# Two-layer token mixer with Strassen-Winograd projections, attention and recurrent heads

A Trainium2 kernel in Tile, and a series of changes to it. Each change is traced through the code, then its result is given.

The kernel computes most projections in `proj_S`, which takes weight units two at a time and replaces eight block products by the seven named in `SM`: `HSRC` and `WSUM` give the operand sums, and `MDST` says how each product enters the four output blocks `cc`. Every operand is split into a high and a low float32r part, TensorE accumulates three matmuls per k block in a PSUM tile, and ScalarE copies or VectorE adds that tile into the "ev" tiles `ct[0]` and `ct[1]`. For the first layer, `lead` scales the input in `xs` and `Combos.fill` forms the sums and splits each of the seven activation combinations just before its product; the combination at position i of `SM` lives in slot i of the one-buffer pool `hs`, where slots 5 and 6 first hold `cs` and `xl`. Results are spilled to DRAM and reloaded by the attention, recurrent and pooling heads. Order comes from tracked reads and writes of each tile and from slots, which pass to a new tile only when every access to the old one is done.

## The inputs

The reference program's inputs, by name, type and shape:

~~~text
x: float32 [1, 512, 2048]
mem: float32 [1, 256, 2048]
mix_norm_g: float32 [1, 2048]
w_in: float32 [1, 2048, 6408]
lru_conv_w: float32 [1, 4, 512]
lru_conv_b: float32 [1, 512]
lru_wa: float32 [1, 4, 128, 128]
lru_ba: float32 [1, 512]
lru_wx: float32 [1, 4, 128, 128]
lru_bx: float32 [1, 512]
lru_lambda: float32 [1, 512]
ml_conv_w: float32 [1, 4, 768]
ml_conv_b: float32 [1, 768]
ml_wq: float32 [1, 192, 4, 4]
ml_wk: float32 [1, 192, 4, 4]
ml_wv: float32 [1, 192, 4, 4]
ml_bi: float32 [1, 4]
ml_bf: float32 [1, 4]
ml_norm_g: float32 [1, 768]
w_out: float32 [1, 2048, 2048]
xa_norm_g: float32 [1, 2048]
mem_norm_g: float32 [1, 2048]
xa_wq: float32 [1, 2048, 512]
xa_wkv: float32 [1, 2048, 1024]
xa_wo: float32 [1, 512, 2048]
final_norm_g: float32 [2048]
mem_2: float32 [1, 256, 2048]
g_pre_2: float32 [1, 2048]
g_post_2: float32 [1, 2048]
g_mem_2: float32 [1, 2048]
w_in_2: float32 [1, 2048, 19472]
b_merge_2: float32 [1, 4, 2048]
w_pool_2: float32 [1, 4, 256, 256]
pool_scale_2: float32 [1, 1024]
w_alpha_2: float32 [1, 16, 512]
b_alpha_2: float32 [1, 512]
g_gla_2: float32 [1, 1024]
w_mem_kv_2: float32 [1, 2048, 1024]
w_br_pool_2: float32 [1, 1024, 2048]
w_br_swa_2: float32 [1, 512, 2048]
w_br_gla_2: float32 [1, 1024, 2048]
w_br_mem_2: float32 [1, 512, 2048]
w_out_2: float32 [1, 2048, 2048]
~~~

## The kernel

This version passes the check below. Parts that the changes do not touch are left out, as marked.

~~~python
from contextlib import ExitStack
import concourse.bass as bass
import concourse.tile as tile
from concourse import mybir
from concourse.masks import make_identity
from concourse._compat import with_exitstack
F32 = mybir.dt.float32
F32R = mybir.dt.float32r
I32 = mybir.dt.int32
AF = mybir.ActivationFunctionType
ALU = mybir.AluOpType
AX = mybir.AxisListType
P = 128
T = 512
D = 2048
KD = 16
BIG = 1e30
ML_H = 4
ML_DH = 192
MO_H = 6
SWA_HPG = 4
MO_SLOPES = [2.0 ** (-2.0 * (i + 1)) for i in range(4)] + [2.0 ** (-1.0), 2.0 ** (-3.0)]
SWA_SLOPES = [2.0 ** (-8.0 * (i + 1) / 12.0) for i in range(12)]
ISQ128 = 128.0 ** -0.5
PAR = {}
# ... lines 26 to 32 left out
NPAR = _n
@with_exitstack
def kernel_body(ctx: ExitStack, tc: tile.TileContext, I: dict, out: bass.AP, dbg=None):
    nc = tc.nc
    dbg = dbg or {}
    cst = ctx.enter_context(tc.tile_pool(name="cst", bufs=1))
    wp = ctx.enter_context(tc.tile_pool(name="wp", bufs=2))
    hs = ctx.enter_context(tc.tile_pool(name="hs", bufs=1))
    io = ctx.enter_context(tc.tile_pool(name="io", bufs=2))
    dr = ctx.enter_context(tc.tile_pool(name="dr", bufs=1, space=bass.MemoryType.DRAM))
    lin = ctx.enter_context(tc.tile_pool(name="lin", bufs=3, space=bass.MemoryType.PSUM))
    mx = ctx.enter_context(tc.tile_pool(name="mx", bufs=3, space=bass.MemoryType.PSUM))
    tp = ctx.enter_context(tc.tile_pool(name="tp", bufs=2, space=bass.MemoryType.PSUM))
    LD = nc.sync
    ST = nc.sync
    def mxp():
        return mx.tile([P, T], F32, tag="mx", name="mx")
    def tpp():
        return tp.tile([P, T], F32, tag="tp", name="tp")
    ident = cst.tile([P, P], F32, name="ident")
    make_identity(nc, ident)
    ones = cst.tile([P, P], F32, name="ones")
    nc.vector.memset(ones, 1.0)
    par = cst.tile([P, NPAR], F32, name="par")
    LD.dma_start(par, I["cpar"])
    def pc(name, j=0, n=1):
        o = PAR[name][0] + j
        return par[:, o:o + n]
    hpar = cst.tile([P, 96], F32, name="hpar")
    HPO = {}
# ... lines 63 to 68 left out
    gg = cst.tile([P, KD], F32, name="gg")
    nc.vector.tensor_tensor(gg, pc("fin_g", 0, KD), pc("pre_g", 0, KD), op=ALU.mult)
    def hc(name, j):
        return hpar[:, HPO[name] + j:HPO[name] + j + 1]
    dm = cst.tile([P, T], F32, name="dm")
    nc.gpsimd.iota(dm, pattern=[[1, T]], base=-384, channel_multiplier=-1, allow_small_or_imprecise_dtypes=True)
    dw = cst.tile([P, 256], F32, name="dw")
# ... lines 76 to 79 left out
    d32 = cst.tile([P, P], F32, name="d32")
# ... lines 81 to 84 left out
    def reset_mask(pool, tag, parts, chunk, bufs=1):
        t = pool.tile([P, T], F32, tag=tag, name=f"r{chunk}", bufs=bufs)[:parts]
        nc.gpsimd.memset(t, 1.0)
        nc.gpsimd.memset(t.rearrange("p (a b) -> p a b", b=chunk)[:, :, 0:1], 0.0)
        return t
    def split_tiles():
        return (wp.tile([P, 1024], F32R, tag="whi", name="whi", bufs=2),
                wp.tile([P, 1024], F32R, tag="wlo", name="wlo", bufs=2))
    def split_w(src, n):
        hi, lo = split_tiles()
        split_to(hi[:, :n], lo[:, :n], src)
        return hi, lo
    def load_w(src):
        raw = wp.tile([P, 2048], F32, tag="raw", name="raw", bufs=3)
        LD.dma_start(raw[:, :src.shape[1]], src)
        return raw
    def split_to(hi, lo, src):
        nc.scalar.copy(hi, src)
        nc.vector.tensor_tensor(lo, src, hi.bitcast(F32), op=ALU.subtract)
    class Plain:
        def __init__(self, tiles, per=4):
            self.t, self.per = tiles, per
        def hi(self, kt):
            return self.t[kt // self.per][:, 0, kt % self.per]
        def lo(self, kt):
            return self.t[kt // self.per][:, 1, kt % self.per]
    def slot(i, shape, dt=F32, name="sl"):
        return hs.tile(shape, dt, tag=f"s{i}", name=f"{name}{i}")
    def plain(slots):
        return Plain([slot(i, [P, 2, 4, T], F32R, "h") if isinstance(i, int) else i for i in slots])
    def mm3(ps, whi, wlo, H, kt, first, last):
        nc.tensor.matmul(ps, whi, H.hi(kt), start=first, stop=False)
        nc.tensor.matmul(ps, whi, H.lo(kt), start=False, stop=False)
        nc.tensor.matmul(ps, wlo, H.hi(kt), start=False, stop=last)
    def linp():
        return lin.tile([P, T], F32, tag="lin", name="lin")
    def proj_T(units, nk, H, evac):
        ct = 0
        ps = None
        for u in units:
            raw = load_w(u)
# ... lines 126 to 135 left out
                        ct += 1
    def proj_K(units, H, k0, nk, evac):
        for ct in range(units.shape[0]):
            raw = load_w(units[ct])
            ps = linp()
            i = 0
            while i < nk:
                n = min(nk - i, (nk + 1) // 2 if nk > 8 else nk)
                whi, wlo = split_w(raw[:, i * P:(i + n) * P], n * P)
                for b in range(n):
                    s = slice(b * P, (b + 1) * P)
                    mm3(ps, whi[:, s], wlo[:, s], H, k0 + i + b, i + b == 0, i + b == nk - 1)
                i += n
            evac(ct, ps)
    SM = ("a", "b", "s2", "s1", "s4", "s3", "d")
    HSRC = {"s1": ("c", "d", ALU.add), "s2": ("s1", "a", ALU.subtract), "s3": ("a", "c", ALU.subtract),
            "s4": ("b", "s2", ALU.subtract)}
    WSRC = {"a": "11", "b": "21", "s2": "t2", "s3": "t3", "s1": "t1", "s4": "22", "d": "t4"}
    WSUM = {"t1": ("12", "11"), "t2": ("22", "t1"), "t3": ("22", "12"), "t4": ("21", "t2")}
    MDST = {"a": (("11", None), ("21", None)), "b": (("11", "11"),), "s2": (("21", "21"),), "s1": (("22", "21"),),
            "s4": (("12", "22"),), "s3": (("21", "21"), ("22", "22")), "d": (("21", "21"),)}
    class Combos:
        def __init__(self):
            self.t = {m: slot(i, [P, 2, 8, 256], F32R, "c") for i, m in enumerate(SM)}
        def fill(self, part, m):
            for v in ("s1", "s2") if m == "s2" else (m,):
                if v in HSRC and (v, m) != ("s1", "s1"):
                    x, y, op = HSRC[v]
                    for kg in range(2):
                        eng = nc.gpsimd if kg else nc.vector
                        eng.tensor_tensor(part[v][kg], part[x][kg], part[y][kg], op=op)
            for kg in range(2):
                ks = slice(4 * kg, 4 * kg + 4)
                split_to(self.t[m][:, 0, ks], self.t[m][:, 1, ks], part[m][kg])
        def put(self, k, h1, h2, buf):
            part = {"a": h1[:, :256], "c": h1[:, 256:], "b": h2[:, :256], "d": h2[:, 256:]}
            for m, (x, y, op) in HSRC.items():
                part[m] = buf()
                nc.gpsimd.tensor_tensor(part[m], part[x], part[y], op=op)
            return [(self.t[m][:, 0, k], self.t[m][:, 1, k], part[m]) for m in SM]
        @staticmethod
        def scale(xs, g, rb, kgs):
            for kg in kgs:
                for j in range(4):
                    x, gc = xs[kg][:, j], g(4 * kg + j)
                    if j % 2:
                        nc.vector.scalar_tensor_tensor(x, x, gc, rb, op0=ALU.mult, op1=ALU.mult)
                    else:
                        nc.scalar.activation(x, x, AF.Copy, scale=gc)
                        eng = nc.gpsimd if j else nc.vector
                        eng.tensor_tensor(x, x, rb, op=ALU.mult)
    def proj_S(units, C, fns, lead=None):
        for pr in range(0, len(units), 2):
            r1, r2 = load_w(units[pr]), load_w(units[pr + 1])
            part = {"11": r1[:, :1024], "21": r1[:, 1024:], "12": r2[:, :1024], "22": r2[:, 1024:]}
            ct = [ev_tile() for _ in range(2)]
            cc = {f"{t + 1}{j + 1}": fns[pr + j].half(ct[j], t) for j in range(2) for t in range(2)}
            f1, f2 = fns[pr].src, fns[pr + 1].src
            for m in SM:
                if lead:
                    lead(m)
                v = WSRC[m]
                for nm in ("t1", "t2") if m == "s2" else (v,):
                    if nm in WSUM and nm not in part:
                        x, y = WSUM[nm]
                        part[nm] = part[y] if nm == "t4" else wp.tile([P, 1024], F32, tag="ws", name="ws")
                        nc.gpsimd.tensor_tensor(part[nm], part[x], part[y], op=ALU.subtract)
                whi, wlo = split_w(part[v], 1024)
                ps = linp()[:, :256]
                h = C.t[m]
                for k in range(8):
                    s = slice(k * P, (k + 1) * P)
                    nc.tensor.matmul(ps, whi[:, s], h[:, 0, k], start=(k == 0), stop=False)
                    nc.tensor.matmul(ps, whi[:, s], h[:, 1, k], start=False, stop=False)
                    nc.tensor.matmul(ps, wlo[:, s], h[:, 0, k], start=False, stop=(k == 7))
                for o, x in MDST[m]:
                    p = f1(ps) if o in ("11", "21") else f2(ps)
                    if x is None:
                        nc.scalar.copy(cc[o], p)
                    else:
                        nc.vector.tensor_tensor(cc[o], cc[x], p, op=ALU.add)
            for j in range(2):
                fns[pr + j].finish(ct[j])
    def narrow(raw, n, C, scratch):
        def pack(src, i):
            t = scratch(i, [P, 8, 2 * n], F32R)
            split_to(t[:, :, :n], t[:, :, n:], src)
            return t
# ... lines 224 to 227 left out
        ps = linp()
        for t, terms in enumerate((((p1, "a"), (p2, "b")), ((p1, "s1"), (p3, "d")))):
            i = 0
            for pk, m in terms:
# ... lines 232 to 237 left out
    def sub(units, a, b):
        return [units[i] for i in range(a, b)]
    scr = {}
    def spill(name, src, view=None):
        d = dr.tile([src.shape[0], T], F32, tag=name, name=name)
        scr[name] = d
        ST.dma_start(d, src)
        if name in dbg:
            nc.gpsimd.dma_start(dbg[name], src)
    def ev_tile():
        return io.tile([P, T], F32, tag="ev", name="ev", bufs=4)
    flip = [0]
    def copy_any(dst, src):
        flip[0] ^= 1
        if flip[0]:
            nc.scalar.copy(dst, src)
        else:
            nc.vector.tensor_copy(dst, src)
    rr = None
    def rescale(t):
        if rr is not None:
            nc.vector.tensor_tensor(t, t, rr, op=ALU.mult)
    def rescale_perm(t, perm):
        if rr is not None:
            tv = t if perm is None else t.rearrange("p (c l) -> p c l", c=perm)
            rv = rr if perm is None else rr.rearrange("p (l c) -> p c l", c=perm)
            nc.vector.tensor_tensor(tv, tv, rv, op=ALU.mult)
    class Raw:
        def __init__(self, name, perm=None):
            self.name, self.perm = name, perm
        def half(self, t, i):
            if self.perm is None:
                return t[:, i * 256:(i + 1) * 256]
            n = 256 // self.perm
            return t.rearrange("p (c l) -> p c l", c=self.perm)[:, :, i * n:(i + 1) * n]
        def src(self, ps):
            return ps if self.perm is None else ps.rearrange("p (l c) -> p c l", c=self.perm)
        def finish(self, t):
            rescale_perm(t, self.perm)
            spill(self.name, t)
    class Silu2(Raw):
        def finish(self, t):
            rescale(t)
            th = io.tile([P, T], F32, tag="th", name="th")
            nc.scalar.activation(th, t, AF.Tanh, scale=0.5)
            nc.vector.scalar_tensor_tensor(t, th, 1.0, t, op0=ALU.add, op1=ALU.mult)
            spill(self.name, t)
    class Tanh(Raw):
        def __init__(self, name, bias):
            super().__init__(name)
            self.bias = bias
        def finish(self, t):
            rescale(t)
            nc.scalar.activation(t, t, AF.Tanh, scale=0.5, bias=self.bias)
            spill(self.name, t)
    def ld_stage(src, n=T):
        t = io.tile([P, T], F32, tag="st", name="st")
        LD.dma_start(t[:, :n], src)
        return t
    def ld_mix(src, parts=P):
        t = mp.tile([P, T], F32, tag="mst", name="mst", bufs=2)[:parts]
        LD.dma_start(t, src)
        return t
    def y_tile():
        return mp.tile([P, T], F32, tag="yo", name="yo", bufs=2)
    class Sq:
        def __init__(self, pool, n=T, tag="acc", bufs=2, eng=None):
            self.n, self.c, self.late = n, 0, None
            self.eng = [eng] if eng else [nc.vector, nc.gpsimd]
            self.a = [pool.tile([P, T], F32, tag=tag, name="acc", bufs=bufs)[:, :n] for _ in self.eng]
        def flush(self):
            if self.late:
                k, q = self.late
                self.eng[k].tensor_tensor(self.a[k], self.a[k], q, op=ALU.add)
                self.late = None
        def add(self, src, scale=1.0, eng=None, late=False):
            self.flush()
            k = self.c % len(self.eng)
            if self.c < len(self.eng):
                nc.scalar.activation(self.a[k], src, AF.Square, scale=scale)
            else:
                q = io.tile([P, T], F32, tag="th", name="sq")[:, :self.n]
                if eng:
                    eng.tensor_tensor(q, src, src, op=ALU.mult)
                else:
                    nc.scalar.activation(q, src, AF.Square, scale=scale)
# ... lines 324 to 327 left out
        def mean_sq(self, dst_ps, col):
            self.flush()
            m = len(self.a)
            for i in range(self.n // P):
                for k in range(m):
                    nc.tensor.matmul(dst_ps[:, col + i:col + i + 1], self.a[k][:, i * P:(i + 1) * P], ones[:, 0:1],
                                     start=(k == 0), stop=(k == m - 1))
    def rsqrt(r, x, t, n, scale, bias):
        nc.vector.tensor_scalar(t, x, scale, bias, op0=ALU.mult, op1=ALU.add)
        nc.scalar.activation(r, t, AF.Sqrt)
        nc.vector.reciprocal(r, r)
        nc.vector.scalar_tensor_tensor(t, t, -0.5, r, op0=ALU.mult, op1=ALU.mult)
        nc.vector.tensor_tensor(t, t, r, op=ALU.mult)
        nc.vector.scalar_tensor_tensor(r, t, 1.5, r, op0=ALU.add, op1=ALU.mult)
    def rstd_of(ms_ps, col, nt):
        r = io.tile([P, 8], F32, tag="rst", name="rst", bufs=4)
        rsqrt(r[:, 4:4 + nt], ms_ps[:, col:col + nt], r[:, :nt], nt, 1.0 / D, 1e-6)
        return r[:, 4:4 + nt]
    def bcast_cols(cols, nt, pool, tag, bufs=1):
        pb = mxp()
        for i in range(nt):
            dg = io.tile([P, P], F32, tag="dg", name="dg", bufs=2)
            nc.vector.tensor_scalar_mul(dg, ident, cols[:, i:i + 1])
            nc.tensor.matmul(pb[:, i * P:(i + 1) * P], ones, dg, start=True, stop=True)
        rb = pool.tile([P, nt * P], F32, tag=tag, name="rb", bufs=bufs)
        nc.scalar.copy(rb, pb[:, :nt * P])
        return rb
    def load_H(H, names):
        for kt, nm in enumerate(names):
            s = ld_stage(scr[nm])
            split_to(H.hi(kt), H.lo(kt), s)
    class MemKV:
        def __init__(self, src, g, wk_units, wv_units, pre):
            self.src, self.g, self.units, self.pre = src, g, (wk_units, wv_units), pre
            self.d = [dr.tile([P, 1024], F32, tag=f"{pre}{k}", name=f"{pre}{k}") for k in range(2)]
        def unit(self, kind, u, pv, buf):
            if kind == 0 and u == 0:
                self.sq = Sq(io, 256, "ev", 4)
            mraw = load_w(self.src[:, 4 * u:4 * u + 4].rearrange("p a b -> p (a b)"))
            raw = load_w(self.units[kind][u])
            for hf in range(2):
                ab = []
                for b in range(2):
# ... lines 371 to 373 left out
                    mhi, mlo = t[:, 0], t[:, 1]
                    ab.append((mhi, mlo))
                    nc.scalar.activation(mhi, x, AF.Copy, scale=gc)
                    nc.vector.scalar_tensor_tensor(mlo, x, gc, mhi.bitcast(F32), op0=ALU.mult, op1=ALU.subtract)
# ... lines 378 to 388 left out
        def finish(self, kind, pv):
            if kind == 0:
                ms = tpp()
                self.sq.mean_sq(ms, 0)
                self.rs = cst.tile([P, 2], F32, tag="mrs", name="mrs")
                nc.vector.tensor_copy(self.rs, rstd_of(ms, 0, 2))
            d = self.d[kind]
            for r in range(2):
                t = io.tile([P, T], F32, tag="th", name="kvt")
                nc.scalar.activation(t, pv[r], AF.Copy, scale=self.rs[:, r:r + 1])
                if kind == 0:
                    pt = tpp()
                    for h in range(4):
                        nc.tensor.transpose(pt[:, h * P:(h + 1) * P], t[:, h * P:(h + 1) * P], ident)
                    nc.scalar.copy(t, pt)
                    ST.dma_start(d.rearrange("p (h b) -> p h b", h=4)[:, :, r * P:(r + 1) * P], t.rearrange("p (h b) -> p h b", h=4))
                else:
                    ST.dma_start(d[:, r * T:(r + 1) * T], t)
        def part(self, kind, buf, ps=linp):
            pv = [ps() for _ in range(2)]
            for u in range(4):
                self.unit(kind, u, pv, buf)
            self.finish(kind, pv)
    def ld_kv(pool, kv):
        kT = pool.tile([P, 4, 256], F32, tag="x4a", name="akT")
        LD.dma_start(kT.rearrange("p a b -> p (a b)"), kv[0])
        vN = [ld_stage(kv[1][:, r * T:(r + 1) * T]) for r in range(2)]
        return kT, vN
    S0 = ExitStack()
    kp_ = S0.enter_context(tc.tile_pool(name="kp0", bufs=1))
    xs = [kp_.tile([P, 4, T], F32, name=f"xc{i}") for i in range(2)]
    xl = slot(6, [P, 8, T], name="xl")
    xs += [xl[:, 0:4], xl[:, 4:8]]
    cs = slot(5, [P, 4, 4, 256], name="cs")
    halves = lambda c, t: [xs[c + i][:, :, t * 256:(t + 1) * 256] for i in range(2)]
    part = {"a": halves(0, 0), "c": halves(0, 1), "b": halves(2, 0), "d": halves(2, 1), "s1": [cs[:, 0], cs[:, 1]],
            "s2": [cs[:, 2], cs[:, 3]], "s3": halves(0, 0), "s4": [cs[:, 2], cs[:, 3]]}
    sq = Sq(io, T, "ev", 4)
    for i in range(8):
        j = 2 * (i % 2)
        LD.dma_start(xs[i // 2][:, j:j + 2], I["xT"][:, 2 * i:2 * i + 2])
        for k in range(2):
            sq.add(xs[i // 2][:, j + k], eng=nc.vector if i % 2 and k else None)
    ms = tpp()
    sq.mean_sq(ms, 0)
    rb = bcast_cols(rstd_of(ms, 0, 4), 4, io, "ev", 4)
    C = Combos()
    def lead(m):
        if m in ("a", "b"):
            C.scale(xs, lambda kt: pc("mix_g", kt), rb, (0, 1) if m == "a" else (2, 3))
        if m == "d":
            for i in range(2):
                dc = xs[i][:, :, 256:]
                (nc.gpsimd.tensor_copy if i else nc.scalar.copy)(dc, part["d"][i])
            part["d"] = halves(0, 1)
        C.fill(part, m)
    mkv = MemKV(I["memT"], "mem_g", I["xa_wk"], I["xa_wv"], "xkv")
    mkv.part(0, lambda i, dt: kp_.tile([P, T], dt, tag="kv", name="kv"))
    wl1 = I["w_in"]
    proj_S(sub(wl1, 0, 2), C, [Raw("mo_q0"), Raw("mo_k0")], lead)
    S0.close()
    PA = ExitStack()
    mp = PA.enter_context(tc.tile_pool(name="mp", bufs=1))
    def log1p_exp_neg_abs(u, a, z):
        nc.vector.scalar_tensor_tensor(a, z, -1.0, z, op0=ALU.mult, op1=ALU.max)
        nc.scalar.activation(a, a, AF.Exp, scale=-1.0)
        nc.vector.tensor_scalar_add(u, a, 1.0)
        nc.vector.scalar_tensor_tensor(a, u, -1.0, a, op0=ALU.add, op1=ALU.subtract)
        nc.scalar.activation(u, u, AF.Ln)
        nc.vector.tensor_tensor(u, u, a, op=ALU.subtract)
    XW = T + 3
    def mtile(tag, shape=None, name=None, bufs=1):
        return mp.tile(shape or [P, XW], F32, tag=tag, name=name or tag, bufs=bufs)
    def mlstm_gates():
        row = lambda tag: mtile(tag)[0:4, :T]
        ig, z, lf, b, e, tmp = (row(t) for t in ("oq", "ok", "ovN", "opT", "osc0", "osc1"))
        M = cst.tile([P, T], F32, tag="rr", name="mM")[0:4]
        gb = mp.tile([4, 2], F32, name="gb")
# ... lines 467 to 477 left out
        mprev = mp.tile([4, 8], F32, name="mprev")
# ... lines 479 to 492 left out
        for c in range(4):
            s = slice(c * P, (c + 1) * P)
            for q, src in enumerate((e, sint, emm, wt)):
                if q == 3 and c == 3:
                    continue
                nc.tensor.transpose(ct[:, (c * 4 + q) * 4:(c * 4 + q) * 4 + 4], src[:, s], ident[0:4, 0:4])
        col = mp.tile([P, 4, 4, 4], F32, name="mcol")
        colf = col.rearrange("p c q h -> p (c q h)")
        nc.vector.tensor_copy(colf[:, 0:60], ct[:, 0:60])
        wk = mp.tile([P, 3, 4], F32, name="mwk")
        nc.vector.tensor_scalar_mul(wk, col[:, 0:3, 3, :], float(ML_DH) ** -0.5)
        so = tpp()
        sd = mp.tile([4, 3, 4], F32, name="msd")
# ... lines 506 to 508 left out
        sold = mp.tile([P, 3, 4], F32, name="msold")
        nc.vector.tensor_copy(sold.rearrange("p c h -> p (c h)"), so[:, 0:12])
        return dict(col=col, wk=wk, sold=sold, M=M)
    def to_N(src, dst):
        pt = tpp()
        for c in range(4):
            nc.tensor.transpose(pt[:, c * P:(c + 1) * P], src[:, c * P:(c + 1) * P], ident)
        nc.scalar.copy(dst, pt)
        return dst.rearrange("p (a b) -> p a b", a=4)
    def moba_head(h):
# ... lines 519 to 523 left out
        for i in range(4):
# ... lines 525 to 529 left out
            m = mp.tile([P, 4], F32, tag="om", name="om", bufs=2)
# ... lines 531 to 538 left out
            pT = mtile("opT")
            nc.scalar.copy(pT[:, :n], pt[:, :n])
            for j in range(i + 1):
                nc.tensor.matmul(po[:, i * P:(i + 1) * P], vN[:, j], pT[:, j * P:(j + 1) * P], start=(j == 0), stop=(j == i))
# ... lines 543 to 546 left out
    for h in range(MO_H):
        f = [Raw(f"mo_q{h}"), Raw(f"mo_k{h}"), Raw(f"mo_v{h}"), Silu2(f"mo_z{h}")]
        i = 0 if h else 2
        proj_S(sub(wl1, 4 * h + i, 4 * h + 4), C, f[i:])
        if h:
            moba_head(h - 1)
        else:
            graw = mtile("ok", [P, KD, 8])
            LD.dma_start(graw, I["w_if"])
            gps = narrow(graw, 8, C, lambda i, sh, dt: mp.tile(sh, dt, tag=("osc0", "osc1", "opT", "ovN", "oq")[i], name="nw"))
# ... lines 557 to 559 left out
            G = mlstm_gates()
    proj_S(sub(wl1, 24, 32), C, [Raw(f"lru_x{j}") for j in range(4)] + [Silu2(f"lru_z{j}") for j in range(4)])
    moba_head(MO_H - 1)
    lc = mp.tile([P, 3, 4], F32, name="lc")
# ... lines 564 to 606 left out
    for g in range(4):
        lru_tile(g)
    proj_S(sub(wl1, 32, 50), C, [Raw(f"ml_u{j}") for j in range(6)] + [Raw(f"ml_o{j}") for j in range(6)]
           + [Silu2(f"ml_z{j}") for j in range(6)])
    bdm = mtile("bdm", [P, P])
    nc.gpsimd.memset(bdm, 1.0)
# ... lines 613 to 617 left out
    bw = mp.tile([P, 3, 6, 4], F32, name="bw")
# ... lines 619 to 622 left out
    def mlstm_pair(p, G):
        col, wk, sold, M = G["col"], G["wk"], G["sold"], G["M"]
        X = slot(4, [P, 4096], name="mX")
        Y = slot(5, [P, 4096], name="mY")
        Z = slot(6, [P, 4096], name="mZ")
# ... lines 628 to 647 left out
        for j in range(3):
# ... lines 649 to 668 left out
            if j < 2:
                nc.scalar.copy(vN[:, :, j, 0:128], pv)
            else:
                for hh in range(2):
                    nc.scalar.copy(vN[:, :, hh, 128:192], pv[:, :, hh * 64:(hh + 1) * 64])
            kp = tpp()
            for c in range(3):
# ... lines 676 to 691 left out
        for hh in range(2):
# ... lines 693 to 695 left out
            sel = mp.tile([4, P], F32, tag="msel", name="msel")
# ... lines 697 to 707 left out
            nc.vector.scalar_tensor_tensor(dtf, sp, float(ML_DH) ** -0.5, dtf, op0=ALU.mult, op1=ALU.mult)
            Cp = None
            for c in range(4):
                s = slice(c * P, (c + 1) * P)
# ... lines 712 to 758 left out
    H = plain([0, 1, 2, 3])
    def take(names, k0):
        for i, nm in enumerate(names):
            t = ld_stage(scr[nm])
            split_to(H.hi(k0 + i), H.lo(k0 + i), t)
    take([f"y_lru{j}" for j in range(4)] + [f"y_mo{j}" for j in range(6)], 0)
    def ev_x1a(ct, ps):
        s = ld_stage(I["xT"][:, ct])
        t = ev_tile()
        nc.vector.tensor_tensor(t, ps, s, op=ALU.add)
        spill(f"x1a_{ct}", t)
    proj_K(I["w_out_a"], H, 0, 10, ev_x1a)
    mkv.part(1, lambda i, dt: mp.tile([P, T], dt, tag=("oq", "ok", "ovN", "opT")[i], name="kv"))
# ... lines 772 to 774 left out
    PB = ExitStack()
    xp = PB.enter_context(tc.tile_pool(name="xp", bufs=1))
    HX = plain([0, 1, 4, 5])
    sq = Sq(xp)
    def ev_x1(ct, ps):
        s = ld_stage(scr[f"x1a_{ct}"])
        t = ev_tile()
        nc.vector.tensor_tensor(t, ps, s, op=ALU.add)
        sq.add(t)
        g = pc("xa_g", ct)
        nc.scalar.activation(HX.hi(ct), t, AF.Copy, scale=g)
        nc.vector.scalar_tensor_tensor(HX.lo(ct), t, g, HX.hi(ct).bitcast(F32), op0=ALU.mult, op1=ALU.subtract)
        spill(f"x1_{ct}", t)
# ... lines 788 to 790 left out
    rx = cst.tile([P, 4], F32, name="rx")
# ... lines 792 to 801 left out
    HO = plain([xp.tile([P, 2, 4, T], F32R, name="ho")])
    def att_mem_head(q, kT, vN, h, pT, e, done):
        po = mxp()
        for i2 in range(2):
            sp = mxp()
            for a in range(2):
                i = 2 * i2 + a
                nc.tensor.matmul(sp[:, a * 256:(a + 1) * 256], q[:, i * P:(i + 1) * P], kT, start=True, stop=True)
            spv = sp.rearrange("p (a s) -> p a s", a=2)
            m = io.tile([P, 4, 2], F32, tag="am", name="am")
            nc.vector.reduce_max(m[:, 0], spv, axis=AX.X)
            nc.vector.tensor_scalar_mul(m[:, 1], m[:, 0], -ISQ128)
            ee = e[i2].rearrange("p (a s) -> p a s", a=2)
            for a in range(2):
                nc.scalar.activation(ee[:, a], spv[:, a], AF.Exp, scale=ISQ128, bias=m[:, 1, a:a + 1], accum_out=m[:, 2, a:a + 1])
            nc.vector.reciprocal(m[:, 3], m[:, 2])
            for a in range(2):
                nc.vector.tensor_scalar_mul(ee[:, a], ee[:, a], m[:, 3, a:a + 1])
            pt = tpp()
            for s in range(2):
                for a in range(2):
                    nc.tensor.transpose(pt[:, (2 * s + a) * P:(2 * s + a + 1) * P], ee[:, a, s * P:(s + 1) * P], ident)
            for s in range(2):
                copy_any(pT[s][:, i2 * 256:(i2 + 1) * 256], pt[:, s * 256:(s + 1) * 256])
        for s in range(2):
            nc.tensor.matmul(po, vN[s][:, h * P:(h + 1) * P], pT[s], start=(s == 0), stop=(s == 1))
        done(h, po)
# ... lines 829 to 835 left out
    for kind in range(2):
        mkv.part(kind, lambda i, dt: mv2[:, i])
    nkv = mkv.d
    s1 = Sq(xp, T, "acc", 2, nc.vector)
    s2 = Sq(xp, T, "acc", 2, nc.gpsimd)
    C = Combos()
    pair, jobs = [None], []
    sums, nsum = wp.tile([P, 2048], F32, tag="raw", name="hsum", bufs=3), [0]
    def sum_buf():
        nsum[0] = (nsum[0] + 1) % 8
        return sums[:, nsum[0] * 256:(nsum[0] + 1) * 256]
    def ev_x2(i, ps):
        ct = i // 2 + 8 * (i % 2)
        s1.flush()
        s2.flush()
        s = ld_stage(scr[f"x1_{ct}"])
        t = ev_tile()
        nc.vector.tensor_tensor(t, ps, s, op=ALU.add)
        s1.add(t, late=True)
        s2.add(t, scale=pc("fin_g", ct), late=True)
        spill(f"x2_{ct}", t)
        if i % 2 == 0:
            pair[0] = wp.tile([P, 1024], F32, tag="ws", name="hn")
        h = pair[0][:, (i % 2) * T:(i % 2 + 1) * T]
        nc.vector.scalar_tensor_tensor(h, t, gg[:, ct:ct + 1], rb, op0=ALU.mult, op1=ALU.mult)
        if i % 2:
            if jobs:
                for j in jobs.pop(0):
                    split_to(*j)
            jobs.append(C.put(i // 2, pair[0][:, :T], h, sum_buf))
    proj_T(sub(I["xa_wo"], 0, 4), 4, HO, ev_x2)
    for j in jobs[0]:
        split_to(*j)
    ms = tpp()
    s1.mean_sq(ms, 0)
    s2.mean_sq(ms, 4)
    r1 = rstd_of(ms, 0, 4)
    m2 = io.tile([P, 8], F32, tag="rst", name="rst2", bufs=4)
# ... lines 874 to 876 left out
    r12 = io.tile([P, 8], F32, tag="rst", name="r12", bufs=4)
# ... lines 878 to 880 left out
    rr = bcast_cols(r12, 4, cst, "rr")
    rb1 = bcast_cols(r1, 4, io, "ev", 4)
    spill("rb1", rb1)
    PB.close()
    PE_ = ExitStack()
    mp = PE_.enter_context(tc.tile_pool(name="mp2", bufs=1))
    wl2 = I["w_in_2"]
    u0 = 0
    def seg_proj(fns):
        nonlocal u0
        proj_S(sub(wl2, u0, u0 + len(fns)), C, fns)
        u0 += len(fns)
    def m2t(name="m2"):
        return mp.tile([P, T], F32, tag="m2", name=name, bufs=4)
    rcw = mp.tile([P, 16], F32, name="rcw")
    nc.gpsimd.iota(rcw, pattern=[[1, 16]], base=1, channel_multiplier=0, allow_small_or_imprecise_dtypes=True)
    nc.vector.reciprocal(rcw, rcw)
    def pool_group(g):
        w = 2 << g
        wpl = mp.tile([P, 2, 256], F32, tag="x4b", name="pw")
        LD.dma_start(wpl, I["w_pool"][:, g])
        pl = mp.tile([P, 2, T], F32, tag="x4a", name="pp")
        for j in range(2):
            x = m2t("px")
            LD.dma_start(x, scr[f"pa{2 * g + j}"])
            cur = x
            for lv in range(g + 1):
                sh = 1 << lv
                nx = m2t("ps")
                nc.vector.tensor_copy(nx[:, 0:sh], cur[:, 0:sh])
                nc.vector.tensor_tensor(nx[:, sh:], cur[:, sh:], cur[:, :T - sh], op=ALU.add)
                cur = nx
            nc.vector.scalar_tensor_tensor(pl[:, j], cur, 1.0 / w, x, op0=ALU.mult, op1=ALU.subtract)
            nc.vector.tensor_tensor(cur[:, 0:w], cur[:, 0:w], rcw[:, 0:w], op=ALU.mult)
            nc.vector.tensor_tensor(pl[:, j, 0:w], cur[:, 0:w], x[:, 0:w], op=ALU.subtract)
        for d in range(2):
            ps = mxp()
            for j in range(2):
                nc.tensor.matmul(ps, wpl[:, j, d * P:(d + 1) * P], pl[:, j], start=(j == 0), stop=(j == 1))
            z = ld_mix(scr[f"pg{2 * g + d}"])
            y = y_tile()
            nc.vector.scalar_tensor_tensor(y, ps, hc("pool_s", 2 * g + d), z, op0=ALU.mult, op1=ALU.mult)
            spill(f"y_a{2 * g + d}", y)
    lraw = mp.tile([P, KD, 16], F32, tag="x4a", name="lraw")
    LD.dma_start(lraw, I["w_lr"])
    lps = narrow(lraw, 16, C, lambda i, sh, dt: mp.tile(sh, dt, tag="m2", name="nw", bufs=4))
# ... lines 927 to 929 left out
    for g in range(4):
        f = [Raw(f"pa{2 * g}"), Raw(f"pa{2 * g + 1}"), Silu2(f"pg{2 * g}"), Silu2(f"pg{2 * g + 1}")]
        seg_proj(f)
    seg_proj([Raw(f"mq{j}") for j in range(4)] + [Silu2(f"mz{j}") for j in range(4)])
    nkT, nvN = ld_kv(mp, nkv)
    def mem_done(h, po):
        z = ld_mix(scr[f"mz{h}"])
        y = y_tile()
        nc.vector.scalar_tensor_tensor(y, po, 0.5, z, op0=ALU.mult, op1=ALU.mult)
        spill(f"y_m{h}", y)
    for h in range(4):
        q = ld_mix(scr[f"mq{h}"])
        pT = [m2t("apT") for _ in range(2)]
        e = [m2t("ae") for _ in range(2)]
        att_mem_head(q, nkT[:, h], nvN, h, pT, e, mem_done)
    PERM = {0: None, 1: 4, 2: 16}
    swa_fns = []
    for hp in range(2):
        hh2 = (2 * hp, 2 * hp + 1)
        swa_fns += [Raw(f"s{n}0{hh}") for hh in hh2 for n in ("q", "k")] + [Raw(f"sv0{hh}") for hh in hh2]
        swa_fns += [Silu2(f"sz{hh}") for hh in hh2]
        for g in range(1, 3):
            swa_fns += [Raw(f"s{n}{g}{hh}", PERM[g]) for hh in hh2 for n in ("q", "k")] + [Raw(f"sv{g}{hh}", PERM[g]) for hh in hh2]
    for hh in range(4):
        seg_proj(swa_fns[10 * hh:10 * hh + 10])
        pool_group(hh)
    for h in range(4):
        seg_proj([Raw(f"cq{h}"), Raw(f"ck{h}"), Raw(f"cv{2 * h}"), Raw(f"cv{2 * h + 1}"),
                  Silu2(f"cg{2 * h}"), Silu2(f"cg{2 * h + 1}")])
    for i in range(4):
        seg_proj([Tanh(f"g{i}_{d}", hc("b_merge", 16 * i + d)) for d in range(16)])
    def unperm(g, ap):
        return ap if g == 0 else ap.rearrange("p (l c) -> p c l", c=PERM[g])
    def asperm(g, ap):
        return ap if g == 0 else ap.rearrange("p (c l) -> p c l", c=PERM[g])
    ss = mp.tile([P, 3, 3, 4, 4], F32, name="ss")
    swt = [slot(i, [P, 4096], name="sw") for i in range(2)]
    def p_slice(hh, g, b):
        t = swt[hh // 2][:, 2048 * (hh % 2):]
        if g == 0:
            o = 0 if b == 0 else 128 + 256 * (b - 1)
            return t[:, o:o + (128 if b == 0 else 256)]
        o = 896 + 512 * (g - 1) + 128 * b
        return t[:, o:o + 128]
    def swa_scores(hh):
        for g in range(3):
# ... lines 976 to 998 left out
            nm = io.tile([P, 8], F32, tag="rst", name="wnm", bufs=4)[:, 0:4]
# ... lines 1000 to 1005 left out
    def swa_merge():
# ... lines 1007 to 1009 left out
        la = mp.tile([4, 2, T], F32, tag="x4a", name="wla")
# ... lines 1011 to 1035 left out
    def swa_out(hh):
        acc = m2t("wacc")
        for g in range(3):
            vN = to_N(ld_mix(scr[f"sv{g}{hh}"]), m2t("wvN"))
            po = mxp()
            for b in range(4):
# ... lines 1042 to 1047 left out
                pT = mp.tile([P, 256], F32, tag="x4b" if b % 2 else "x4a", name="wpT")
# ... lines 1049 to 1055 left out
            else:
                nc.vector.tensor_tensor(unperm(g, acc), unperm(g, acc), asperm(g, po), op=ALU.add)
        z = ld_mix(scr[f"sz{hh}"])
        y = y_tile()
        nc.vector.scalar_tensor_tensor(y, acc, 0.5, z, op0=ALU.mult, op1=ALU.mult)
# ... lines 1061 to 1073 left out
    wl_ = mp.tile([32, 2, T], F32, tag="x4a", name="wal")
# ... lines 1075 to 1077 left out
    def gla_head(h):
        A = slot(0, [P, 8, T], name="gA")
        B = slot(1, [P, 8, T], name="gB")
# ... lines 1081 to 1107 left out
        for b in range(4):
            n = P if b < 3 else 64
            nc.tensor.transpose(kp[:n, b * P:(b + 1) * P], k[:, b * P:b * P + n], ident)
        nc.scalar.copy(kN[:, 0:384], kp[:, 0:384])
        nc.scalar.copy(kN[0:64, 384:512], kp[0:64, 384:512])
        for j in range(2):
            v = ld_mix(scr[f"cv{2 * h + j}"])
# ... lines 1115 to 1124 left out
        S = {0: None}
# ... lines 1126 to 1166 left out
    for i, (nm, nk, w, gi, sl) in enumerate((("y_a", 8, "w_br_pool", 0, (4, 5)), ("y_m", 4, "w_br_mem", 3, (6,)),
# ... lines 1168 to 1170 left out
        def ev_branch(ct, ps, i=i, gi=gi):
            g = ld_stage(scr[f"g{gi}_{ct}"])
            if i == 0:
                nc.vector.scalar_tensor_tensor(mg(ct), g, 1.0, ps, op0=ALU.add, op1=ALU.mult)
            else:
                t = ev_tile()
                nc.vector.scalar_tensor_tensor(t, g, 1.0, ps, op0=ALU.add, op1=ALU.mult)
                nc.gpsimd.tensor_tensor(mg(ct), mg(ct), t, op=ALU.add)
        proj_T(sub(I[w], 0, nk), nk, yh, ev_branch)
    FP = ExitStack()
    fp = FP.enter_context(tc.tile_pool(name="fp", bufs=1))
    H = plain([4, 0, 5, 6])
# ... lines 1183 to 1187 left out
    oft = [slot(1, [P, 8, T], name="of"), fp.tile([P, 8, T], F32, name="of2")]
    of = lambda kt: oft[kt // 8][:, kt % 8]
    sq = Sq(fp, T, "acc", 1, nc.vector)
    def ev_o(ct, ps):
        sq.add(ps)
        nc.vector.tensor_scalar_mul(of(ct), ps, pc("post_g", ct))
        t = xmt[ct // 8][:, ct % 8]
        LD.dma_start(t, scr[f"x2_{ct}"])
        nc.vector.scalar_tensor_tensor(t, t, pc("fin_g", ct), rb1, op0=ALU.mult, op1=ALU.mult)
# ... lines 1197 to 1200 left out
    for kt in range(KD):
        eng = nc.gpsimd if kt % 3 == 2 else nc.vector
        o = of(kt)
        eng.tensor_tensor(o, o, rb, op=ALU.mult)
        eng.tensor_tensor(o, o, xmt[kt // 8][:, kt % 8], op=ALU.add)
        LD.dma_start(out[kt * P:(kt + 1) * P, :], o)
    FP.close()
def _layout(inputs):
# ... lines 1209 to 1211 left out
    def blocks(m):
        k, c = m.shape
        nk = k // 128
        cpu = 16 // nk
        u = c // (128 * cpu)
        return np.ascontiguousarray(m.reshape(nk, 128, u, cpu, 128).transpose(2, 1, 3, 0, 4)).reshape(u, 128, 2048)
    def rows_n(m):
        return np.ascontiguousarray(m.reshape(4, 4, 128, 512).transpose(0, 2, 1, 3)).reshape(4, 128, 2048)
    def actT(x):
        n = x.shape[0]
        return np.ascontiguousarray(x.T.reshape(16, 128, n).transpose(1, 0, 2))
    def mlp(off=0):
        s = []
        for p in range(2):
            for h in (2 * p, 2 * p + 1):
                s.append(slice(off + h * 192, off + h * 192 + 128))
            for h in (2 * p, 2 * p + 1):
                s.append(slice(off + h * 192 + 128, off + h * 192 + 192))
        return s
    def ml_order(v):
        return np.concatenate([v[..., s] for s in mlp()], axis=-1)
    o = {}
    o["xT"], o["memT"], o["mem2T"] = actT(a["x"][0]), actT(a["mem"][0]), actT(a["mem_2"][0])
    W = w["w_in"]
    cols = []
    for h in range(6):
        for b in (3336, 4104, 4872, 5640):
            cols.append(W[:, b + h * 128:b + (h + 1) * 128])
    cols.append(W[:, 0:1024])
    cols += [W[:, s] for s in mlp(1024)] + [W[:, s] for s in mlp(1792)] + [W[:, s] for s in mlp(2560)]
    o["w_in"] = blocks(np.concatenate(cols, axis=1))
    o["w_if"] = np.ascontiguousarray(W[:, 3328:3336].reshape(16, 128, 8).transpose(1, 0, 2))
    Wo = w["w_out"]
    tiles = lambda m: np.ascontiguousarray(
        m.reshape(-1, 128, 16, 128).transpose(2, 1, 0, 3)).reshape(16, 128, -1)
    o["w_out_a"] = tiles(np.concatenate([Wo[0:512], Wo[1280:2048]], axis=0))
    o["w_out_b"] = tiles(np.concatenate([Wo[s] for s in mlp(512)], axis=0))
    o["xa_wq"] = blocks(w["xa_wq"])
    o["xa_wo"] = blocks(w["xa_wo"].reshape(512, 2, 8, 128).transpose(0, 2, 1, 3).reshape(512, 2048))
    o["xa_wk"], o["xa_wv"] = rows_n(w["xa_wkv"][:, :512]), rows_n(w["xa_wkv"][:, 512:])
    W = w["w_in_2"]
    off = np.cumsum([0, 1024, 1024, 1536, 1536, 1536, 512, 512, 512, 1024, 1024, 16, 512, 512, 8192]).tolist()
    t = lambda b, j: W[:, off[b] + j * 128:off[b] + (j + 1) * 128]
    cols = []
    for g in range(4):
        cols += [t(0, 2 * g), t(0, 2 * g + 1), t(1, 2 * g), t(1, 2 * g + 1)]
    cols += [t(11, j) for j in range(4)] + [t(12, j) for j in range(4)]
    for hp in range(2):
        hh2 = (2 * hp, 2 * hp + 1)
        for g in range(3):
            cols += [t(b, 4 * g + hh) for hh in hh2 for b in (2, 3)] + [t(4, 4 * g + hh) for hh in hh2]
            if g == 0:
                cols += [t(5, hh) for hh in hh2]
    for h in range(4):
        cols += [t(6, h), t(7, h), t(8, 2 * h), t(8, 2 * h + 1), t(9, 2 * h), t(9, 2 * h + 1)]
    cols.append(W[:, off[13]:])
    o["w_in_2"] = blocks(np.concatenate(cols, axis=1))
    o["w_lr"] = np.ascontiguousarray(W[:, off[10]:off[11]].reshape(16, 128, 16).transpose(1, 0, 2))
    o["mem_wk"], o["mem_wv"] = rows_n(w["w_mem_kv_2"][:, :512]), rows_n(w["w_mem_kv_2"][:, 512:])
    for n in ("pool", "swa", "gla", "mem"):
        o["w_br_" + n] = blocks(w[f"w_br_{n}_2"])
    o["w_out_2"] = blocks(w["w_out_2"])
    col = lambda v: v.reshape(-1, 128).T
    taps = lambda m: m.reshape(4, -1, 128).transpose(2, 1, 0).reshape(128, -1)
    pars = dict(mix_g=col(w["mix_norm_g"]), lru_cw=taps(w["lru_conv_w"]), lru_cb=col(w["lru_conv_b"]),
                lru_ba=col(w["lru_ba"]), lru_bx=col(w["lru_bx"]), lru_lam=col(w["lru_lambda"]),
                ml_cw=taps(ml_order(w["ml_conv_w"])), ml_cb=col(ml_order(w["ml_conv_b"])),
# ... lines 1279 to 1285 left out
    for n in ("ml_wq", "ml_wk", "ml_wv"):
        m = w[n].reshape(768, 4)
        m = np.concatenate([m[s] for s in mlp()], axis=0)
        q.append(m.reshape(6, 128, 4).transpose(1, 0, 2))
    o["ml_qkv"] = np.ascontiguousarray(np.stack(q, axis=1))
    o["lru_w"] = np.ascontiguousarray(np.stack([w["lru_wa"].transpose(1, 0, 2), w["lru_wx"].transpose(1, 0, 2)], axis=1))
# ... lines 1292 to 1294 left out
def kernel(**inputs):
    import numpy as np
    import concourse.bacc as bacc
    from concourse.bass_utils import run_bass_kernel_spmd
    arrays = {f"in_{k}": v for k, v in _layout(inputs).items()}
    nc = bacc.Bacc("TRN2", target_bir_lowering=False, num_devices=1)
    I = {k[3:]: nc.dram_tensor(k, v.shape, mybir.dt.from_np(v.dtype), kind="ExternalInput").ap() for k, v in arrays.items()}
    out = nc.dram_tensor("out_0_dram", (D, T), F32, kind="ExternalOutput").ap()
    with tile.TileContext(nc) as tc:
        kernel_body(tc, I, out)
    r = run_bass_kernel_spmd(nc, [arrays], core_ids=[0])
    return np.ascontiguousarray(np.asarray(r.results[0]["out_0_dram"]).T)[None]
~~~

## The check

Each version is built for the chip and then run in the instruction-level simulator with its race detector on. The run must end, and the outputs must be finite and agree with the reference within bounds. A version can fail by a data race (a PSUM bank conflict among them), a semaphore race, a deadlock, NaN or inf, wrong values, a read of memory that it has not written, or a refusal by the build. The simulator fills memory that was never written with NaN and refuses most reads of bytes that still belong to an earlier tile. Tile gives a tile its slot at its first write; tiles of one tag take their slots in the order in which the code first writes them, while other ready work may be reordered; a deadlock over slots is found when the kernel is built.

## Change 1, to the kernel above

~~~diff
--- before.py
+++ after.py
@@ -152,8 +152,8 @@
             "s4": ("b", "s2", ALU.subtract)}
     WSRC = {"a": "11", "b": "21", "s2": "t2", "s3": "t3", "s1": "t1", "s4": "22", "d": "t4"}
     WSUM = {"t1": ("12", "11"), "t2": ("22", "t1"), "t3": ("22", "12"), "t4": ("21", "t2")}
-    MDST = {"a": (("11", None), ("21", None)), "b": (("11", "11"),), "s2": (("21", "21"),), "s1": (("22", "21"),),
-            "s4": (("12", "22"),), "s3": (("21", "21"), ("22", "22")), "d": (("21", "21"),)}
+    MDST = {"a": (("11", None), ("12", None)), "b": (("11", "11"),), "s2": (("12", "12"),), "s3": (("21", "12"),),
+            "s1": (("22", "21"), ("12", "12")), "s4": (("12", "12"),), "d": (("21", "21"),)}
     class Combos:
         def __init__(self):
             self.t = {m: slot(i, [P, 2, 8, 256], F32R, "c") for i, m in enumerate(SM)}
~~~

The change rewrites MDST so that the second column's sum starts in cc["12"], with cc["21"] and cc["22"] derived from it, and leaves SM as it was. Two things are to be checked: whether every cc entry named as a source in MDST has been written by an earlier product in SM order, and whether the four finished sums contain exactly the products that each output block needs.

`SM` stays `("a", "b", "s2", "s1", "s4", "s3", "d")`. The new `MDST` copies product "a" into `cc["11"]` and `cc["12"]`, adds "b" to `cc["11"]` and adds "s2" to `cc["12"]`. Next comes "s1", whose entry `("22", "21")` issues `nc.vector.tensor_tensor(cc[o], cc[x], p, op=ALU.add)` with `cc["21"]` as a source. The entry that first fills `cc["21"]` is `("21", "12")` under "s3", two products later.

In the first pair `cc["21"]` is columns 256 to 511 of `ct[0]`, and the copy at "a" wrote only columns 0 to 255. `ct[0]` shares the four "ev" slots with `rb` and the "acc" tiles of `Sq`. The unwritten columns still belong to an earlier "acc" tile, so the simulator refuses the read at "s1".

The sums are wrong too. `cc["12"]` already contains the "s1" and "s4" products when "s3" carries it into `cc["21"]`, and `cc["22"]` never receives "a", "s2" and "s3". That fault lies in values formed after the refused read, so the read is met first.

Verdict: it reads memory that it has not written, or goes out of bounds.

Result: the version read memory that it had not written, or went out of bounds.

~~~text
RuntimeError: Attempt to read data for sbuf tensor ev_490 (id: 109) accessed memory that's potentially conflicting with
  - acc_121 (line 307, id: 19)
~~~

## Change 2, to the kernel above

~~~diff
--- before.py
+++ after.py
@@ -422,7 +422,7 @@
     cs = slot(5, [P, 4, 4, 256], name="cs")
     halves = lambda c, t: [xs[c + i][:, :, t * 256:(t + 1) * 256] for i in range(2)]
     part = {"a": halves(0, 0), "c": halves(0, 1), "b": halves(2, 0), "d": halves(2, 1), "s1": [cs[:, 0], cs[:, 1]],
-            "s2": [cs[:, 2], cs[:, 3]], "s3": halves(0, 0), "s4": [cs[:, 2], cs[:, 3]]}
+            "s2": [cs[:, 2], cs[:, 3]], "s3": halves(0, 0), "s4": halves(0, 0)}
     sq = Sq(io, T, "ev", 4)
     for i in range(8):
         j = 2 * (i % 2)
@@ -434,7 +434,7 @@
     rb = bcast_cols(rstd_of(ms, 0, 4), 4, io, "ev", 4)
     C = Combos()
     def lead(m):
-        if m in ("a", "b"):
+        if m in ("a", "s1"):
             C.scale(xs, lambda kt: pc("mix_g", kt), rb, (0, 1) if m == "a" else (2, 3))
         if m == "d":
             for i in range(2):
~~~

The change places part["s4"] in the a half of xs instead of cs, and calls C.scale on xs[2] and xs[3] at "s1" instead of "b". Two things are to be checked: whether part["a"] still holds a when C.fill forms s3, and whether xs[2] and xs[3] are scaled before C.fill splits b and forms s1 from c and d.

`part["a"]`, `part["s3"]` and now `part["s4"]` are all `halves(0, 0)`, columns 0 to 255 of `xs[0]` and `xs[1]`. `SM` has "s4" before "s3". `C.fill(part, "s4")` writes b - s2 into those columns for both `kg`, and `C.fill(part, "s3")` then subtracts `part["c"]` from what it finds there. The split of "s3" receives b - s2 - c in place of a - c.

`proj_S` calls `lead(m)` ahead of each product. At "b", `lead` now goes straight to `C.fill`, which splits the b half of `xs[2]` and `xs[3]` without `mix_g` or `rb`. At "s2", `fill` forms s1 from c, scaled at "a", and d, still raw; s2 takes over the error. Scaling happens at "s1", but the test `(v, m) != ("s1", "s1")` keeps `fill` from forming s1 again, so the stale sum is split.

The scaling fault comes first, at "b", and the lost a follows at "s3". Both read written memory, so nothing stops the run. `C` feeds the layer's `proj_S` calls on `wl1`, and wrong values reach the output.

Verdict: it gives wrong values.

Result: the version gave wrong values.

~~~text
output 0 (1, 512, 2048): relative error 1.013e+00 (under 2e-2 is asked for); farthest at (0, 370, 2002): 3.923452615737915 for -6.121796131134033
~~~

## Change 3, to the kernel above

~~~diff
--- before.py
+++ after.py
@@ -147,7 +147,7 @@
                     mm3(ps, whi[:, s], wlo[:, s], H, k0 + i + b, i + b == 0, i + b == nk - 1)
                 i += n
             evac(ct, ps)
-    SM = ("a", "b", "s2", "s1", "s4", "s3", "d")
+    SM = ("a", "b", "s2", "s3", "s1", "s4", "d")
     HSRC = {"s1": ("c", "d", ALU.add), "s2": ("s1", "a", ALU.subtract), "s3": ("a", "c", ALU.subtract),
             "s4": ("b", "s2", ALU.subtract)}
     WSRC = {"a": "11", "b": "21", "s2": "t2", "s3": "t3", "s1": "t1", "s4": "22", "d": "t4"}
~~~

The change moves "s3" ahead of "s1" and "s4" in SM, which reorders the products and renumbers the slots of C.t. Two things are to be checked: whether cc["22"] is written before the "s3" entry of MDST reads it, and whether all reads of cs are over before C.t["s4"] is first written in slot 5.

In `MDST`, `cc["22"]` is first written by the "s1" entry `("22", "21")`. "s3" now stands ahead of "s1", and its entry `("22", "22")` uses `cc["22"]` as a source. That is a read of unwritten columns, but it can happen only in a run, and the build comes first.

`enumerate(SM)` now puts "s4" at index 5, so `C.t["s4"]` and `cs` share tag `s5`, and `hs` has `bufs=1`. `part["s4"]` is `[cs[:, 2], cs[:, 3]]`. At "s4", `fill` writes b - s2 there and calls `split_to`, whose `nc.scalar.copy(hi, src)` has `hi` in `C.t["s4"]` and `src` in `cs`. This first write needs the one slot; `cs` holds it until its last read; that same copy is one of the remaining reads. The circle is closed and the build deadlocks.

A second circle stands in "ws": t1 and t2 hold both slots when "s3" asks for t3, and t1 is still to be split at "s1", whose "whi" tile comes behind the one filled from t3.

Verdict: it deadlocks.

Result: the version deadlocked.

~~~text
DeadlockException: Deadlock detected!
Tile c5_210 (needed by I-704, InstTensorCopy from kernel.py::102) is waiting for a slot of tag 's5' of pool 'hs' (bufs=1); all of that tag's slots are held by cs5_119.
Tile ws_633 (needed by I-634, InstTensorTensor from kernel.py::202) is waiting for a slot of tag 'ws' (without tag= or offset=, a tile's tag is its name) of pool 'wp' (bufs=2); all of that tag's slots are held by ws_593, ws_595.
Tile mZ6_7235 (needed by I-7236, InstMemset from kernel.py::644) is waiting for a slot of tag 's6' of pool 'hs' (bufs=1); all of that tag's slots are held by c6_211.
Tile mX4_7233 (needed by I-7237, InstMemset from kernel.py::645) is waiting for a slot of tag 's4' of pool 'hs' (bufs=1); all of that tag's slots are held by c4_209.
[cut]
~~~

## Change 4, to the kernel above

~~~diff
--- before.py
+++ after.py
@@ -147,7 +147,7 @@
                     mm3(ps, whi[:, s], wlo[:, s], H, k0 + i + b, i + b == 0, i + b == nk - 1)
                 i += n
             evac(ct, ps)
-    SM = ("a", "b", "s2", "s1", "s4", "s3", "d")
+    SM = ("a", "b", "s2", "s1", "d", "s4", "s3")
     HSRC = {"s1": ("c", "d", ALU.add), "s2": ("s1", "a", ALU.subtract), "s3": ("a", "c", ALU.subtract),
             "s4": ("b", "s2", ALU.subtract)}
     WSRC = {"a": "11", "b": "21", "s2": "t2", "s3": "t3", "s1": "t1", "s4": "22", "d": "t4"}
@@ -158,12 +158,11 @@
         def __init__(self):
             self.t = {m: slot(i, [P, 2, 8, 256], F32R, "c") for i, m in enumerate(SM)}
         def fill(self, part, m):
-            for v in ("s1", "s2") if m == "s2" else (m,):
-                if v in HSRC and (v, m) != ("s1", "s1"):
-                    x, y, op = HSRC[v]
-                    for kg in range(2):
-                        eng = nc.gpsimd if kg else nc.vector
-                        eng.tensor_tensor(part[v][kg], part[x][kg], part[y][kg], op=op)
+            for v in {"s2": ("s1", "s2"), "s4": ("s3", "s4")}.get(m, ()):
+                x, y, op = HSRC[v]
+                for kg in range(2):
+                    eng = nc.gpsimd if kg else nc.vector
+                    eng.tensor_tensor(part[v][kg], part[x][kg], part[y][kg], op=op)
             for kg in range(2):
                 ks = slice(4 * kg, 4 * kg + 4)
                 split_to(self.t[m][:, 0, ks], self.t[m][:, 1, ks], part[m][kg])
@@ -436,11 +435,6 @@
     def lead(m):
         if m in ("a", "b"):
             C.scale(xs, lambda kt: pc("mix_g", kt), rb, (0, 1) if m == "a" else (2, 3))
-        if m == "d":
-            for i in range(2):
-                dc = xs[i][:, :, 256:]
-                (nc.gpsimd.tensor_copy if i else nc.scalar.copy)(dc, part["d"][i])
-            part["d"] = halves(0, 1)
         C.fill(part, m)
     mkv = MemKV(I["memT"], "mem_g", I["xa_wk"], I["xa_wv"], "xkv")
     mkv.part(0, lambda i, dt: kp_.tile([P, T], dt, tag="kv", name="kv"))
~~~

The change reorders SM to end in "d", "s4", "s3", forms s3 and s4 together in fill, and drops lead's copy of part["d"]. Two things are to be checked: whether xl keeps b and d until their last reads, ahead of C.t["s3"] in slot 6, and whether cs has had its last read when C.t["s4"] is first written in slot 5.

`xl` is slot 6 and holds b and d. b is read by its split at "b" and by b - s2, formed at "s4". d is read by c + d at "s2" and by its split at "d", which goes from `xl` into slot 4. `C.t["s3"]` is now index 6 and is first written at "s3", from `halves(0, 0)` in the pool `kp_`. Every read of `xl` stands ahead of that write and none needs slot 6 to be free, so this place closes no circle of its own.

`C.t["s4"]` is index 5, the tag `s5` of `cs`, with one slot. `part["s4"]` is still `[cs[:, 2], cs[:, 3]]`. At "s4", `fill` stores b - s2 in `cs`, and `split_to` then issues `nc.scalar.copy(hi, src)`, reading `cs` and writing `C.t["s4"]` for the first time.

The copy waits for the only `s5` slot. `cs` gives it up after its last read. The copy itself, and the subtraction for `lo` behind it, are among its remaining reads. One slot is held by the tile that the waiting instruction must read, so the build ends in a deadlock.

Verdict: it deadlocks.

Result: the version deadlocked.

~~~text
DeadlockException: Deadlock detected!
Tile c5_210 (needed by I-702, InstTensorCopy from kernel.py::102) is waiting for a slot of tag 's5' of pool 'hs' (bufs=1); all of that tag's slots are held by cs5_119.
Tile mX4_7231 (needed by I-7235, InstMemset from kernel.py::639) is waiting for a slot of tag 's4' of pool 'hs' (bufs=1); all of that tag's slots are held by c4_209.
Tile mZ6_7233 (needed by I-7234, InstMemset from kernel.py::638) is waiting for a slot of tag 's6' of pool 'hs' (bufs=1); all of that tag's slots are held by c6_211.
Tile msel_7435 (needed by I-7436, InstTensorCopy from kernel.py::691) is waiting for a slot of tag 'msel' (without tag= or offset=, a tile's tag is its name) of pool 'mp' (bufs=1); all of that tag's slots are held by msel_7355.
[cut]
~~~

## Change 5, to the kernel above

~~~diff
--- before.py
+++ after.py
@@ -147,7 +147,7 @@
                     mm3(ps, whi[:, s], wlo[:, s], H, k0 + i + b, i + b == 0, i + b == nk - 1)
                 i += n
             evac(ct, ps)
-    SM = ("a", "b", "s2", "s1", "s4", "s3", "d")
+    SM = ("a", "b", "s2", "s1", "d", "s4", "s3")
     HSRC = {"s1": ("c", "d", ALU.add), "s2": ("s1", "a", ALU.subtract), "s3": ("a", "c", ALU.subtract),
             "s4": ("b", "s2", ALU.subtract)}
     WSRC = {"a": "11", "b": "21", "s2": "t2", "s3": "t3", "s1": "t1", "s4": "22", "d": "t4"}
@@ -158,12 +158,11 @@
         def __init__(self):
             self.t = {m: slot(i, [P, 2, 8, 256], F32R, "c") for i, m in enumerate(SM)}
         def fill(self, part, m):
-            for v in ("s1", "s2") if m == "s2" else (m,):
-                if v in HSRC and (v, m) != ("s1", "s1"):
-                    x, y, op = HSRC[v]
-                    for kg in range(2):
-                        eng = nc.gpsimd if kg else nc.vector
-                        eng.tensor_tensor(part[v][kg], part[x][kg], part[y][kg], op=op)
+            for v in {"s2": ("s1", "s2"), "s4": ("s3", "s4")}.get(m, ()):
+                x, y, op = HSRC[v]
+                for kg in range(2):
+                    eng = nc.gpsimd if kg else nc.vector
+                    eng.tensor_tensor(part[v][kg], part[x][kg], part[y][kg], op=op)
             for kg in range(2):
                 ks = slice(4 * kg, 4 * kg + 4)
                 split_to(self.t[m][:, 0, ks], self.t[m][:, 1, ks], part[m][kg])
@@ -422,7 +421,7 @@
     cs = slot(5, [P, 4, 4, 256], name="cs")
     halves = lambda c, t: [xs[c + i][:, :, t * 256:(t + 1) * 256] for i in range(2)]
     part = {"a": halves(0, 0), "c": halves(0, 1), "b": halves(2, 0), "d": halves(2, 1), "s1": [cs[:, 0], cs[:, 1]],
-            "s2": [cs[:, 2], cs[:, 3]], "s3": halves(0, 0), "s4": [cs[:, 2], cs[:, 3]]}
+            "s2": [cs[:, 2], cs[:, 3]], "s3": halves(0, 0), "s4": halves(0, 1)}
     sq = Sq(io, T, "ev", 4)
     for i in range(8):
         j = 2 * (i % 2)
@@ -436,11 +435,6 @@
     def lead(m):
         if m in ("a", "b"):
             C.scale(xs, lambda kt: pc("mix_g", kt), rb, (0, 1) if m == "a" else (2, 3))
-        if m == "d":
-            for i in range(2):
-                dc = xs[i][:, :, 256:]
-                (nc.gpsimd.tensor_copy if i else nc.scalar.copy)(dc, part["d"][i])
-            part["d"] = halves(0, 1)
         C.fill(part, m)
     mkv = MemKV(I["memT"], "mem_g", I["xa_wk"], I["xa_wv"], "xkv")
     mkv.part(0, lambda i, dt: kp_.tile([P, T], dt, tag="kv", name="kv"))
~~~

The change reorders SM to end in "d", "s4", "s3", forms s3 and s4 together in fill, puts part["s4"] in the c half of xs, and drops the copy of part["d"]. Two things are to be checked: whether c is read for the last time before s4 overwrites it, and whether cs and xl are finished with before C.t["s4"] and C.t["s3"] take slots 5 and 6.

c is read in two places: c + d, formed at "s2", and a - c. Both s3 and s4 are now formed at "s4", from the tuple `("s3", "s4")`, so for each `kg` a - c is issued before b - s2 writes `halves(0, 1)`. The tracked write after read holds b - s2 back until a - c has read c. s3 goes into the a columns, whose other reads, the split at "a" and s1 - a at "s2", were issued earlier, and s4 into the c columns, so neither destroys the other.

`cs` now carries only s1 and s2. Its reads are the forming of s2, the splits at "s2" and "s1", and b - s2 at "s4". The split of s4 reads `xs[0]` and `xs[1]`, so the first write of `C.t["s4"]` in slot 5 waits for reads that do not need that slot.

After the scaling, `xl` is read by the splits at "b" and "d", by c + d and by b - s2. `C.t["d"]` is slot 4, so d needs no copy. `C.t["s3"]`, slot 6, is filled afterwards from `halves(0, 0)`, and `xl` has had its last read. The new order also suits `MDST` and "ws": "s4" reads `cc["22"]` after "s1" writes it and before "s3" adds to it, and t1 has been split at "s1" when t3 is asked for at "s3".

Verdict: it passes the check.

Result: the version passed the check.
